# A change to a kernel

A Trainium2 kernel in raw Bass. Each change is traced through the code before it is run; then its result is given, and at the end why.

## The inputs

From the reference program:

~~~python
D_MODEL = 1024
BATCH = 1
SEQ = 256
DEPTH = 2
DEC_BATCH = 8
DEC_SEQ = 1
PAST_LEN = 1024
PAGE_SIZE = 128
N_EVEN = (DEPTH + 1) // 2
N_ODD = DEPTH // 2
H_A = 8
HD_A = 64
GDN_CONV = 4
GDN_CHUNK = 64
H_B = 8
DK_B = 64
DV_B = 64
HGRN_CHUNK = 32
H_C = 8
HD_C = 64
MOBA_BLOCK = 256
MOBA_TOPK = 3
MOBA_QBLOCK = 64
N_BUCKETS = 32
MAX_DISTANCE = 128
S5_GROUPS = 32
S5_GROUP_CH = 16
S5_STATE = 64
N_MEM = 256
MEM_H = 4
MEM_HD = 128
D_FF = 2816
FFN_CONV = 3
EPS = 1e-6
EV_IN = 4 * H_A * HD_A + 2 * H_A + H_B * (2 * DK_B + 2 * DV_B)
OD_IN = 3 * H_C * HD_C + S5_GROUPS * S5_GROUP_CH
EV_OUT = H_A * HD_A + H_B * DV_B
OD_OUT = H_C * HD_C + S5_GROUPS * S5_GROUP_CH
kernel_name = 'hybrid_gdn_hgrn2_moba_s5_decoder_step'
~~~

The reference program's inputs, by name, type and shape:

~~~text
x_prompt: float32 [1, 256, 1024]
x_sample: float32 [8, 1, 1024]
state_gdn_conv: float32 [1, 8, 3, 1536]
state_gdn: float32 [1, 8, 8, 64, 64]
state_hgrn: float32 [1, 8, 8, 64, 64]
cache_moba_k: float32 [1, 80, 128, 8, 64]
cache_moba_v: float32 [1, 80, 128, 8, 64]
state_s5_re: float32 [1, 8, 32, 64]
state_s5_im: float32 [1, 8, 32, 64]
cache_mem_k: float32 [2, 8, 256, 4, 128]
cache_mem_v: float32 [2, 8, 256, 4, 128]
state_ffn_conv: float32 [2, 8, 2, 2816]
page_table: int32 [8, 8]
mem_prompt: float32 [1, 256, 1024]
rel_bias: float32 [32, 8]
hgrn_lb_raw: float32 [3, 512]
norm_mix: float32 [2, 1024]
norm_mem: float32 [2, 1024]
norm_memkv: float32 [2, 1024]
norm_ffn: float32 [2, 1024]
mem_wq: float32 [2, 1024, 512]
mem_wkv: float32 [2, 1024, 1024]
mem_gq: float32 [2, 128]
mem_gk: float32 [2, 128]
mem_wo: float32 [2, 512, 1024]
ffn_w_gu: float32 [2, 1024, 5632]
ffn_conv_w: float32 [2, 3, 2816]
ffn_conv_b: float32 [2, 2816]
ffn_w_down: float32 [2, 2816, 1024]
ev_w_in: float32 [1, 1024, 4112]
ev_w_out: float32 [1, 1024, 1024]
gdn_conv_w: float32 [1, 4, 1536]
gdn_A_log: float32 [1, 8]
gdn_dt_bias: float32 [1, 8]
gdn_norm: float32 [1, 64]
hgrn_norm: float32 [1, 64]
od_w_in: float32 [1, 1024, 2048]
od_w_out: float32 [1, 1024, 1024]
moba_gq: float32 [1, 64]
moba_gk: float32 [1, 64]
s5_A_re: float32 [1, 32, 64]
s5_A_im: float32 [1, 32, 64]
s5_log_dt: float32 [1, 32]
s5_B_re: float32 [1, 32, 64, 16]
s5_B_im: float32 [1, 32, 64, 16]
s5_C_re: float32 [1, 32, 16, 64]
s5_C_im: float32 [1, 32, 16, 64]
s5_D: float32 [1, 32, 16]
s5_glu_w: float32 [1, 512, 1024]
~~~

## The kernel

This version passes the check below. Parts that the changes do not touch are left out, as marked.

~~~python
import math
from contextlib import ExitStack
import numpy as np
import concourse.bass as bass
from concourse import mybir
F32 = mybir.dt.float32
I32 = mybir.dt.int32
R32 = mybir.dt.float32r
ALU = mybir.AluOpType
ACT = mybir.ActivationFunctionType
AX = mybir.AxisListType.X
D = 1024
KC = D // 128
L = 256
NS = 8
T = L + NS
H = 8
HC = 4
HD = 64
CHK = 128
NCH = L // CHK
HCK = 32
MH = 4
NM = 256
DFF = 2816
FT = DFF // 128
PAGES = 8
POOL_PAGES = 80
NT = 16
# ... lines 30 to 34 left out
SLOTS = 4
SLOTW = FT * 128
# ... lines 37 to 92 left out
def make_plan():
    order, slots, slot_of = [], [], {}
    used = [0]
    def lin(name, tiles, per_slot, cols, first=0, after=None):
        for m in range(first, tiles):
            if m % per_slot == 0:
                slots.append(("w", name, m // per_slot, cols, None))
            slot_of[(name, m)] = len(slots) - 1
            order.append(("lin", name, m))
            slots[-1] = slots[-1][:4] + (("lin", name, m),)
            if after:
                after(m)
# ... lines 105 to 109 left out
        slot_of[(name, i)] = len(slots) - 1
# ... lines 111 to 145 left out
    order.append(("ss", "mix", 0))
# ... lines 147 to 153 left out
    G4 = [(t, par) for t in range(NCH) for par in range(2)]
    for g in G4:
        order.append(("KK", g))
    for g in G4:
        order.append(("X1", g))
    for l in range(1, LEV):
        for g in G4:
            order.append(("T1", l, g))
        for g in G4:
# ... lines 163 to 165 left out
    for n in ("TL", "WL"):
        for g in G4:
# ... lines 168 to 170 left out
            order.extend([("ks", 0), ("ks", 1)])
        order.extend([("u", t), ("o", t, 0), ("o", t, 1), ("S", "gdn", t)])
    lin("ev_in_b", 4, 2, 2048)
    for i in range(HC):
        order.append(("su", "gdn", i))
    lin("ev_in_b", 8, 2, 2048, 4)
# ... lines 177 to 182 stand in the diff
        order.append(("att", g))
    for k in range(L // HCK):
# ... lines 185 to 198 stand in the diff
    order.append(("bx",))
    lin("od_in", 16, 2, 2048, 8, lambda m: order.append(("hn", "moba", m - 8)))
    order.extend([("vt", 0), ("vt", 1), ("bs", 0), ("bs", 1)])
    def pages(i, part):
        if (i, part) == (2, 0):
# ... lines 204 to 226 left out
    order.extend([("s5y", 3), ("sx", "moba")])
    lin("glu", 8, 4, 2048)
    lin("od_out", 4, 2, 2048)
    order.append(("ss", "memkv", 1))
    lin("od_out", KC, 2, 2048, 4)
    memory(1)
    ffn(1)
    return order, slots, slot_of
def build(nc, A):
    order, slots, slot_of = make_plan()
# ... lines 237 to 245 left out
    slot_value, seen = [], [0] * SLOTS
    for s, (kind, _, _, _, _) in enumerate(slots):
        seen[s % SLOTS] += 16 * (4 if kind == "page" else 1)
        slot_value.append(seen[s % SLOTS])
    with ExitStack() as ctx:
# ... lines 251 to 256 left out
        def sem(name):
            return ctx.enter_context(nc.semaphore(name))
        banks = [ctx.enter_context(nc.psum_tensor(f"bank{i}", [128, 512], F32)) for i in range(NBANK)]
        def bank(key):
            return banks[no[key] % NBANK]
# ... lines 262 to 266 left out
        ring, ring_r = split_sb("ring", [128, SLOTS, SLOTW])
# ... lines 268 to 270 left out
        mix, mix_r = split_sb("mix", [128, KC, T])
        oT = sb("oT", [128, HC, T])
# ... lines 273 to 288 left out
        WORK = 22600
        work, work_r = split_sb("work", [128, WORK])
        def place(at, *dims, of=None):
            n = int(np.prod(dims))
            assert at + n <= WORK, (at, n)
            v = (work if of is None else of)[:, at:at + n]
            if len(dims) == 2:
                v = v.rearrange("p (a b) -> p a b", a=dims[0])
            if len(dims) == 3:
                v = v.rearrange("p (a b c) -> p a b c", a=dims[0], b=dims[1])
            if len(dims) == 4:
                v = v.rearrange("p (a b c d) -> p a b c d", a=dims[0], b=dims[1], c=dims[2])
            return v, at + n
# ... lines 302 to 307 left out
        ident, ones, bd = cst("ident"), cst("ones"), cst("bd")
# ... lines 309 to 317 left out
        psum_full = sem("psum_full")
        psum_free = [sem(f"psum_free{i}") for i in range(NBANK)]
        ring_full = [sem(f"ring_full{i}") for i in range(SLOTS)]
        con2_in = sem("con2_in")
        (con_in, vec_in, x_in, pages_in, hist_in, memx_in, sgs_in, shs_in, fh_in, s5_in, bias_in) = [
            sem(n) for n in ("con_in", "vec_in", "x_in", "pages_in", "hist_in", "memx_in", "sgs_in", "shs_in",
                             "fh_in", "s5_in", "bias_in")]
        act_step, dve_step, pool_step = sem("act_step"), sem("dve_step"), sem("pool_step")
        msq_ready, pages_used = sem("msq_ready"), sem("pages_used")
        sq_ready, r_ready, h_ready = sem("sq_ready"), sem("r_ready"), sem("h_ready")
        dt_ready, gate_min, gate_written = sem("dt_ready"), sem("gate_min"), sem("gate_written")
        sum_ready, x2_in, h_normed, zg_ready = [sem(n) for n in ("sum_ready", "x2_in", "h_normed", "zg_ready")]
        hsq_ready, hr_ready, hn_done = sem("hsq_ready"), sem("hr_ready"), sem("hn_done")
        mix_ready, stored, sgs_out = sem("mix_ready"), sem("stored"), sem("sgs_out")
        pads_ready, lb_step, gate_rows, conv_done, silu_done = [
            sem(n) for n in ("pads_ready", "lb_step", "gate_rows", "conv_done", "silu_done")]
# ... lines 334 to 341 stand in the diff
            sem(n) for n in ("fpads", "fconv_done", "fsilu_done", "fcopy_done")]
        wh_ready, wl_ready, xh_ready, xl_ready, ah_ready, al_ready, sq_used = [
            sem(n) for n in ("wh_ready", "wl_ready", "xh_ready", "xl_ready", "ah_ready", "al_ready", "sq_used")]
        bx_stored, qk_ready = sem("bx_stored"), sem("qk_ready")
        s5_par, s5_turned, s5_g, s5_end, s5_prod, s5_hs, s5_mats = [
            sem(n) for n in ("s5_par", "s5_turned", "s5_g", "s5_end", "s5_prod", "s5_hs", "s5_mats")]
        eps_ready, relb_ready, s5_gl2 = [sem(n) for n in ("eps_ready", "relb_ready", "s5_gl2")]
        hg_stored, mem_stored, ffn_stored, kv_stored = [
            sem(n) for n in ("hg_stored", "mem_stored", "ffn_stored", "kv_stored")]
        def full(eng, key):
            eng.wait_ge(psum_full, no[key] + 1)
        def drained(eng, key):
            eng.wait_ge(psum_free[no[key] % NBANK], no[key] // NBANK + 1)
        def drain(ins, key):
            return ins.then_inc(psum_free[no[key] % NBANK], 1)
# ... lines 357 to 363 left out
        norms = [k[1:] for k in order if k[0] == "ss"]
        xnorms = [n for n in norms if n[0] != "memkv"]
        hnorms = [n for n in norms if n[0] != "ffn"]
        square_of = lambda m: (hsq[:, 0, :], hsq[:, 1, :], tmp[:, 0, :], tmp[:, 1, :])[(m - 1) % 3 + 1 if m else 0]
        NORM_G = {"mix": "norm_mix", "memkv": "norm_memkv", "mem": "norm_mem", "ffn": "norm_ffn"}
        G4 = [(t, p) for t in range(NCH) for p in range(2)]
# ... lines 370 to 382 left out
        ws1, _ = place(e - 2048, HC, NS, HD)
        gs, _ = place(e, 5, T)
        xx, _ = place(e, 4, 256)
        ws2, e = place(e, HC, NS, HD)
# ... lines 387 to 391 left out
        zg, _ = place(WORK - HC * T, HC, T)
        mt, e2 = place(0, 4, 256)
        moff, _ = place(e2, 4, 256)
        sgs, _ = place(0, HC, NS, HD)
        flat = "p a b -> p (a b)"
        xw = sq[:, :, :].rearrange(flat)[:, 0:2048].rearrange("p (g n) -> p g n", g=4)
        t1, xt = [mix[:, :, :].rearrange(flat)[:, at:at + 1024].rearrange("p (g n) -> p g n", g=4)
                  for at in (0, 1024)]
        KB, BK, QE, VB, KE, QKD, XX = [3204 + 12 * T + n for n in (0, 4 * T, 8 * T, 12 * T, 16 * T, 16 * T + 3072,
                                                                   16 * T + 5120)]
        zq, _ = place(KB, HC, T)
        zh, _ = place(BK, HC, T)
        zi, _ = place(QE, HC, T)
        zf, _ = place(KE, HC, T)
        zk, e = place(KE + 4 * T, HC, T)
        fl, e = place(e, HC, L // HCK)
        assert e <= QKD
        lf, _ = place(VB, HC, L)
# ... lines 410 to 415 stand in the diff
        hws2, _ = place(3204, HC, NS, HD)
        hkt, e = place(e, NCH, 512)
        assert e <= KB
        SH = [place(QKD + 256 * (k % 8), HC, HD)[0] for k in range(8)]
# ... lines 420 to 427 stand in the diff
        msb, e = place(e, 2, 512)
        mpt, e = place(e, 2, 512)
        mqz, e = place(e, MH, NS, 32)
        mpm, e = place(e, 2, NM)
        mps, e = place(e, 4, 4, MH)
# ... lines 433 to 436 left out
        act_, _ = place(0, FT, T)
# ... lines 438 to 456 left out
        spt, _ = place(e - 1024, 4, 4, 4, H)
        ssc, e = place(e, 2, 1024)
        kz, _ = place(e - 1024, HC, NS, 32)
        tb5, _ = place(e - 1024, 2, NT, 32)
# ... lines 461 to 502 left out
        def _(sp):
            early = CON["neg"]
            sp.dma_start(vec[:, :], A["vec"]).then_inc(vec_in, 16)
            sp.dma_start(x[:, 0:4, :], A["x"][:, 0:4, :]).then_inc(x_in, 16)
            sp.dma_start(x[:, 4:KC, :], A["x"][:, 4:KC, :]).then_inc(x2_in, 16)
            sp.dma_start(con[:, 0:early], A["con"][:, 0:early]).then_inc(con_in, 16)
            for s, (kind, name, i, w, _) in s_slots:
                if s == SLOTS:
                    sp.dma_start(con[:, early:], A["con"][:, early:]).then_inc(con2_in, 16)
                    sp.dma_start(pages[:, :], A["pages"]).then_inc(pages_in, 16)
# ... lines 513 to 527 left out
                if kind == "w":
                    sp.dma_start(dst, A[name][i]).then_inc(ring_full[s % SLOTS], 16)
                    continue
                pool = A["pool_k"] if name == "pk" else A["pool_v"]
                for j, page in enumerate(numbers):
                    sp.dma_start(dst[:, 512 * j:512 * (j + 1)].unsqueeze(1),
                                 pool[bass.ds(page, 1)].rearrange("a p n -> p a n")).then_inc(ring_full[s % SLOTS], 16)
        @block.gpsimd
        def _(pool):
            step = Steps(pool, pool_step)
            stores = [0]
            def store(dst, src, done=None):
                pool.dma_start(dst, src).then_inc(done or stored, 16)
                if not done:
                    stores[0] += 1
# ... lines 543 to 545 left out
            pool.dma_start(ch[:, :, :], A["gconv"]).then_inc(hist_in, 16)
# ... lines 547 to 552 left out
            store(A["o_gconv"], cvo[:, :, :])
# ... lines 554 to 556 left out
            full(pool, ("ss", "mix", 0))
# ... lines 558 to 560 left out
            for gi, g in enumerate(G4):
                drained(pool, ("Z", LEV - 1, g))
                nc.gpsimd.tensor_copy(block_of(xw, gi, 1, 1), half_of(xt, gi, 1)).then_inc(xt_wide, 1)
            full(pool, ("TL", G4[3]))
            pool.dma_start(sgs, A["sgs"]).then_inc(sgs_in, 16)
            drained(pool, ("S", "gdn", NCH - 1))
            store(A["o_gdn"], sg[:, :, :])
            pool.wait_ge(sgs_in, 16)
            pool.wait_ge(w_ready, 1)
            nc.gpsimd.tensor_tensor(sgs, sgs, egc[:, :, 1:9].unsqueeze(3).broadcast_to([128, HC, NS, HD]),
                                    ALU.mult).then_inc(sdec_ready, 1)
            pool.wait_ge(sst_ready, 4)
            pool.dma_start(A["o_sgs"], sgs).then_inc(sgs_out, 16)
            pool.wait_ge(sgs_out, 16)
            full(pool, ("sO", "gdn"))
            pool.dma_start(shs, A["shs"]).then_inc(shs_in, 16)
            nc.gpsimd.memset(attb, 0.0).then_inc(att_zero, 1)
            for m in range(4, 8):
                drained(pool, ("lin", "ev_in_b", m))
            pool.wait_ge(exp_ready, 4)
            pool.wait_ge(fk_ready, HC)
            nc.gpsimd.tensor_copy(fl, qin[:, :, HCK - 1::HCK]).then_inc(hg_pool, 1)
# ... lines 583 to 589 stand in the diff
            drained(pool, ("lin", "ev_in_b", 11))
            nc.gpsimd.tensor_tensor(hws2, cst("i2", 64).unsqueeze(1).unsqueeze(1).broadcast_to([128, HC, NS, HD]),
                                    zi[:, :, L:T].unsqueeze(3).broadcast_to([128, HC, NS, HD]),
                                    ALU.mult).then_inc(w_ready, 1)
            drained(pool, ("kv", 7))
            store(A["o_hgrn"], SH[0], hg_stored)
            pool.wait_ge(sst_ready, 8)
            store(A["o_shs"], shs, hg_stored)
            def memory_io(l):
                full(pool, ("lin", "ev_in_b", 15) if l == 0 else ("sx", "moba"))
                pool.dma_start(h[:, :, 0:NM], A["memx"]).then_inc(memx_in, 16)
                pool.wait_ge(hn_done, hn_no[(f"memk{l}", MH - 1)] + 1)
                store(A["o_memk"][l], mk, mem_stored)
                drained(pool, ("lin", f"memv{l}", MH - 1))
                store(A["o_memv"][l], mv, mem_stored)
            def ffn_rows(l):
                full(pool, ("lin", f"wo{l}", KC - 1))
                nc.gpsimd.memset(gb[:, :, 0:2], 0.0).then_inc(fpads, 1)
                pool.dma_start(fh, A["fh"][l]).then_inc(fh_in, 16)
                pool.wait_ge(fh_in, 16 * (l + 1))
# ... lines 610 to 620 left out
                store(A["o_ffn"][l], fo, ffn_stored)
            memory_io(0)
            ffn_rows(0)
            full(pool, ("ss", "mix", 1))
            pool.dma_start(s5b, A["s5b"]).then_inc(s5_in, 16)
            pool.dma_start(s5c, A["s5c"]).then_inc(s5_in, 16)
            pool.wait_ge(ffn_stored, 16)
            pool.dma_start(s5bt, A["s5bt"]).then_inc(s5_in, 16)
            drained(pool, ("bx",))
            pool.dma_start(A["bias_x"], bxs).then_inc(bx_stored, 16)
            full(pool, ("lin", "od_in", 15))
            pool.dma_start(s5h, A["s5h"]).then_inc(s5_in, 16)
            pool.wait_ge(hn_done, hn_no[("moba", 7)] + 1)
            store(A["o_k"], zo[:, 4:8, :], kv_stored)
            drained(pool, ("lin", "od_in", 11))
            store(A["o_v"], zo[:, 8:12, :], kv_stored)
# ... lines 637 to 641 left out
            store(A["o_s5"], s5o[:, :, :, :])
# ... lines 643 to 649 left out
        def _(act):
# ... lines 651 to 662 left out
            def norm(i):
                kind, l = norms[i]
                w = NM if kind == "memkv" else T
                key = ("ss", kind, l)
                log_exp_tables()
                full(act, key)
                if seen["hn"]:
                    act.wait_ge(hr_ready, seen["hn"])
                seen["norm"] += 1
                f(lnb[:, 0, 0:w], bank(key)[:, 0:w], ACT.Ln, scale=1.0 / D, bias=epsc).then_inc(
                    psum_free[no[key] % NBANK], 1)
                drained(act, key)
                f(rs[:, 0:w], lnb[:, 0, 0:w], ACT.Exp, scale=-0.5).then_inc(r_ready, 1)
# ... lines 676 to 687 left out
            def hn_square(name, i, w, src):
                if i >= 2:
                    full(act, ("hn", name, i - 2))
                f(hsq[:, (hn_no[(name, 0)] + i) % 2, 0:w], src, ACT.Square).then_inc(hsq_ready, 1)
            def hn_roots(name, i, w, mean):
# ... lines 693 to 695 left out
                act.wait_ge(r_ready, seen["norm"])
# ... lines 697 to 717 left out
            def copy_out(key, dst, src):
                full(act, key)
                drain(f(dst, src, ACT.Copy), key)
            def samples_out(name, dst, nh, meanwhile=None):
                n = 2 if nh == MH else 4
                act.wait_ge(qz_ready, ["mem0", "moba", "mem1"].index(name) * 2 + 2)
# ... lines 724 to 811 left out
            def o_copy(key, p, at, t):
                full(act, key)
                drain(f(oT[64 * p:64 * p + 64, :, t * 128:(t + 1) * 128],
                        blocks(key, 4, 64 * p, 64 * p + 64), ACT.Copy), key)
            def so_copy(name):
                copy_out(("sO", name), oT[:, :, L:T], bank(("sO", name))[:, 0:32].rearrange("p (c s) -> p c s", c=HC))
# ... lines 818 to 821 left out
            def in_b(m):
                key = ("lin", "ev_in_b", m)
                b = bank(key)[:, 0:T]
                full(act, key)
                if m < 4:
                    f(zf[:, m, :], b, ACT.Sigmoid)
                    drain(f(zk[:, m, :], b, ACT.Sigmoid, scale=-1.0), key)
                elif m < 8:
                    drain(f(zq[:, m - 4, :], b, ACT.Silu), key)
                elif m < 12:
                    drain(f(zi[:, m - 8, :], b, ACT.Copy), key)
# ... lines 833 to 837 left out
            act.wait_ge(fk_ready, HC)
            f(lf, zf[:, :, 0:L], ACT.Ln).then_inc(lf_ready, 1)
            so_copy("gdn")
            for m in range(8, 12):
                in_b(m)
            act.wait_ge(dec_ready, 2)
            f(qx, d1, ACT.Exp).then_inc(exp_ready, 1)
            act.wait_ge(exp_ready, 1)
            f(kx, d1, ACT.Exp, scale=-1.0).then_inc(exp_ready, 1)
            f(qin, bcs, ACT.Exp).then_inc(exp_ready, 1)
            f(ko, d2, ACT.Exp).then_inc(exp_ready, 1)
            def out_rows(name):
                def src(i):
                    drained(act, ("sO", name))
                    return oT[:, i, :]
                return src
            headnorm("gdn", HC, T, 1.0 / HD, out_rows("gdn"), lambda i: in_b(12 + i))
            for t in range(NCH):
                copy_out(("htk", t), hkt[:, t, :], bank(("htk", t))[:, :])
                copy_out(("htv", t), hvt[:, t, :], bank(("htv", t))[:, :])
# ... lines 858 to 874 stand in the diff
                def key_rows(i):
                    drained(act, ("lin", f"memk{l}", i))
                    return mk[:, i, :]
                headnorm(f"memk{l}", MH, NM, 1.0 / 128, key_rows,
                         lambda m: copy_out(("lin", f"memv{l}", m), mv[:, m, :],
                                            bank(("lin", f"memv{l}", m))[:, 0:NM]))
# ... lines 881 to 891 left out
                def probs(i):
                    if i in (2, 4):
                        g = i // 2 - 1
                        key = ("sc", name, g)
                        act.wait_ge(mx_ready, MXN[name] + g + 1)
                        drain(f(mpm[:, g, :], bank(key)[:, 0:NM], ACT.Exp, bias=msm[:, g, 1:2], scale=128 ** -0.5,
                                accum_out=msm[:, g, 2:3]), key)
                attend(name, MH, 128, probs)
# ... lines 900 to 905 stand in the diff
            def weights_high(l, n):
                k = FFN_SLOTS * l + n
                s_ = split_slots[k]
                act.wait_ge(ring_full[s_ % SLOTS], slot_value[s_])
                if k >= 2:
                    full(act, slots[split_slots[k - 2]][4])
                w = slots[s_][3]
                f(w_hi[:, k % 2, 0:w], ring[:, s_ % SLOTS, 0:w], ACT.Copy).then_inc(wh_ready, 1)
            def ffn(l):
                n_ = norms.index(("ffn", l))
                norm(n_)
# ... lines 917 to 944 left out
            norm(norms.index(("mix", 1)))
# ... lines 946 to 1000 left out
            act.wait_ge(kv_stored, 32)
# ... lines 1002 to 1004 left out
            drained(act, ("sx", "moba"))
# ... lines 1006 to 1016 left out
        def _(pe):
            at = [0]
            def begin(key):
                assert order[at[0]] == key, (order[at[0]], key)
                if at[0] >= NBANK:
                    pe.wait_ge(psum_free[at[0] % NBANK], at[0] // NBANK)
                return bank(key)
            def end(ins):
                ins.then_inc(psum_full, 1)
                at[0] += 1
            def mm(out, lhsT, rhs, start=True, stop=True):
                return nc.tensor.matmul(out, lhsT, rhs, start=start, stop=stop, skip_group_check=True)
            def tr(out, in_):
                return nc.tensor.transpose(out, in_, ident)
            def norm(i):
                kind, l = norms[i]
                w = NM if kind == "memkv" else T
                b = begin(("ss", kind, l))
                total = {"memkv": mh[:, 0, :], "ffn": square_of(0)}.get(kind, sq[:, 0, 0:w])
                pe.wait_ge(sum_ready, i + 1)
                end(mm(b[:, 0:w], ones, total))
            def hready(i):
                n = hnorms.index(norms[i])
                return lambda k: pe.wait_ge(h_ready, KC * n + k + 1)
            def open_(key):
                assert at[0] <= no[key] < at[0] + NBANK
                if no[key] >= NBANK:
                    pe.wait_ge(psum_free[no[key] % NBANK], no[key] // NBANK)
                return bank(key)
            def close(ins, key):
                assert order[at[0]] == key
                end(ins)
            def slot(name, i):
                n = slot_of[(name, i)]
                pe.wait_ge(ring_full[n % SLOTS], slot_value[n])
                return ring[:, n % SLOTS, :]
            def slot_done(ins, name, i):
                last = slots[slot_of[(name, i)]][4]
                if last[0] == "used":
                    ins.then_inc(pages_used, 1)
                else:
                    close(ins, last)
            def lin(name, m, kc, per_slot, src, w, ready=None):
                b = begin(("lin", name, m))
                s = slot_of[(name, m)]
                if m % per_slot == 0:
                    pe.wait_ge(ring_full[s % SLOTS], slot_value[s])
                for k in range(kc):
                    if ready and m == 0:
                        ready(k)
# ... lines 1067 to 1072 stand in the diff
                n = split_no[s]
                if m % per_slot == 0:
                    pe.wait_ge(wl_ready, n + 1)
                for k in range(kc):
                    if m == 0:
                        ready(k)
                    o = ((m % per_slot) * kc + k) * 128
                    wh, wl = w_hi[:, n % 2, o:o + 128], ring_r[:, s % SLOTS, o:o + 128]
# ... lines 1081 to 1083 left out
                end(ins)
            def hn(name, i, w, lhsT):
                j = hn_no[(name, i)]
                b = begin(("hn", name, i))
                pe.wait_ge(hsq_ready, j + 1)
                end(mm(b[:, 0:w], lhsT, hsq[:, j % 2, 0:w]))
            def transposes(key, srcs):
                b = begin(key)
                for j, v in enumerate(srcs):
                    ins = tr(b[:, 128 * j:128 * (j + 1)], v)
                end(ins)
            def attend(name, n, hd, q, k, vt, between):
                pbuf, ptb = att_buf[name]
                for i in range(n + 2):
                    if i < n:
                        b = begin(("S", name, i))
# ... lines 1100 to 1103 left out
                        end(ins)
                    between(i, 0)
                    if 0 <= i - 1 < n:
                        b = begin(("PT", name, i - 1))
# ... lines 1108 to 1112 left out
                        end(ins)
# ... lines 1114 to 1123 left out
            def state_update(name, w2, n):
                pe.wait_ge(w_ready, n)
                for c in range(HC):
                    b = begin(("su", name, c))
                    end(mm(b[:, :], bd, w2[:, c, :, :].rearrange("p s v -> p (s v)")))
            def state_out(name, st, q, n):
                pe.wait_ge(sst_ready, 4 * n)
                b = begin(("sO", name))
                for c in range(HC):
                    for s in range(NS):
                        for p in range(2):
                            ps = slice(64 * p, 64 * p + 64)
                            ins = mm(b[ps, c * NS + s:c * NS + s + 1], st[ps, c, s, :], q[ps, c, L + s:L + s + 1])
                end(ins)
# ... lines 1138 to 1176 left out
            def head_products(name, v, t):
                ts = slice(t * 128, (t + 1) * 128)
                b = [open_((name, (t, p))) for p in range(2)]
                for c in range(HC):
                    for p in range(2):
                        ps = slice(64 * p, 64 * p + 64)
# ... lines 1183 to 1235 left out
            for t in range(NCH):
                ts = slice(t * 128, (t + 1) * 128)
                if t:
                    drained(pe, ("S", "gdn", t - 1))
                    b = [open_(("ks", p)) for p in range(2)]
                    for c in range(HC):
                        for p in range(2):
                            ps = slice(64 * p, 64 * p + 64)
                            ins = mm(b[p][:, c * 64:(c + 1) * 64], bk[ps, c, ts], sg[ps, c, :])
                            if c == HC - 1:
                                close(ins, ("ks", p))
                    drained(pe, ("ks", 1))
                b = begin(("u", t))
                for hh_ in range(H):
                    cs = slice(hh_ * 64, (hh_ + 1) * 64)
                    ins = mm(b[:, cs], blk(xw, 2 * t + hh_ % 2, hh_ // 2), (rhst if t else vbtok[:, 0, :])[:, cs])
                end(ins)
                drained(pe, ("u", t))
                b = [open_(("o", t, p)) for p in range(2)]
                pp = [(p, slice(64 * p, 64 * p + 64)) for p in range(2)]
                for c in range(HC):
                    cs = slice(c * 128, (c + 1) * 128)
                    if t:
                        for p, ps in pp:
                            mm(b[p][ps, cs], sg[ps, c, :], qe[ps, c, ts], True, False)
                    for p, ps in pp:
                        hh_ = 2 * c + p
                        ins = mm(b[p][ps, cs], utok[:, hh_ * 64:(hh_ + 1) * 64], blk(qkd, 2 * t + p, c), t == 0, True)
                        if c == HC - 1:
                            close(ins, ("o", t, p))
                b = begin(("S", "gdn", t))
                for hh_ in range(H):
                    ps, cs = slice(64 * (hh_ % 2), 64 * (hh_ % 2) + 64), slice(hh_ * 64, (hh_ + 1) * 64)
                    ins = mm(b[ps, (hh_ // 2) * 64:(hh_ // 2 + 1) * 64], ketok[:, t, cs], utok[:, cs])
                end(ins)
            pe.wait_ge(h_normed, 1)
            for m in range(4):
                lin("ev_in_b", m, KC, 2, h, T)
            state_update("gdn", ws2, 2)
            for m in range(4, 8):
                lin("ev_in_b", m, KC, 2, h, T)
            state_out("gdn", sgs, qkv, 1)
            for m in range(8, 16):
# ... lines 1279 to 1284 stand in the diff
                ts = slice(t * 128, (t + 1) * 128)
                transposes(("htk", t), [ko[:, c, ts] for c in range(HC)])
                drained(pe, ("lin", "ev_in_b", 11))
                transposes(("htv", t), [zi[:, c, ts] for c in range(HC)])
            for t in range(NCH):
                ts = slice(t * 128, (t + 1) * 128)
                b = [open_(("att", (t, p))) for p in range(2)]
                for c in range(HC):
                    for p in range(2):
                        ps = slice(64 * p, 64 * p + 64)
                        ins = mm(b[p][:, c * 128:(c + 1) * 128], kx[ps, c, ts], qx[ps, c, ts])
                        if c == HC - 1:
                            close(ins, ("att", (t, p)))
# ... lines 1298 to 1300 left out
            for k in range(L // HCK):
                t, r = k // 4, k % 4
                rs_ = slice(32 * r, 32 * r + 32)
                b = begin(("kv", k))
                for hh_ in range(H):
                    ps, cs = slice(64 * (hh_ % 2), 64 * (hh_ % 2) + 64), slice(hh_ * 64, (hh_ + 1) * 64)
                    ins = mm(b[ps, (hh_ // 2) * 64:(hh_ // 2 + 1) * 64], hkt[rs_, t, cs], hvt[rs_, t, cs])
                end(ins)
            for t in range(NCH):
                drained(pe, ("kv", 4 * t + 2))
                b = [open_(("ho", (t, p))) for p in range(2)]
                pp = [(p, slice(64 * p, 64 * p + 64)) for p in range(2)]
                for p in range(2):
                    drained(pe, ("att", (t, p)))
                for c in range(HC):
                    for p, ps in pp:
                        hh_ = 2 * c + p
                        mm(b[p][ps, c * 128:(c + 1) * 128], hvt[:, t, hh_ * 64:(hh_ + 1) * 64],
                           blk(attb, 2 * t + p, c), True, False)
                    for r in range(4):
                        k = 4 * t + r
                        if k:
                            for p, ps in pp:
                                ins = mm(b[p][ps, c * 128 + 32 * r:c * 128 + 32 * r + 32], SH[k][ps, c, :],
# ... lines 1325 to 1338 stand in the diff
                    lin(f"memk{l}", m, KC, 2, mh, NM, hready(i))
                norm(i + 1)
                for m in range(MH):
                    lin(f"memv{l}", m, KC, 2, mh, NM)
                    hn(f"memk{l}", m, NM, ones)
# ... lines 1344 to 1355 left out
                def keys(i, part):
                    if part or i >= 4 or i % 2 == 0:
                        return
                    b = open_(("sc", name, i // 2))
# ... lines 1360 to 1362 left out
                    for hh_ in range(MH):
                        for j in range(4):
                            o = (j % 2) * 1024 + hh_ * 256
                            ins = mm(b[32 * j:32 * j + 32, 0:NM], mqz[:, hh_, 2 * i - 2 + j, :],
                                     r[j // 2][:, o:o + NM], hh_ == 0, hh_ == MH - 1)
                            if hh_ == MH - 1 and j % 2:
                                slot_done(ins, f"ck{l}", i - 1 + j // 2)
                attend(name, MH, 128, mq, mk, mvt, keys)
                b = begin(("pt", name, 0))
# ... lines 1372 to 1375 left out
                end(ins)
# ... lines 1377 to 1398 left out
                drained(pe, ("sx", name))
# ... lines 1400 to 1517 left out
            for n in range(0, NT, 2):
                key = ("so", "moba", n // 4)
                b = open_(key) if n % 4 == 0 else bank(key)
# ... lines 1521 to 1533 left out
                if n < 4:
                    for j in (n, n + 1):
                        b5, js = begin(("s5s", j)), slice(32 * j, 32 * j + 32)
                        for c in range(HC):
                            for q in range(2):
                                o = (c * 2 + q) * NS
                                ins = mm(b5[:, o:o + NS], s5b[js, q, c, :], zo[js, 12 + c, L:T])
                        end(ins)
# ... lines 1542 to 1544 left out
            b = begin(("sx", "moba"))
# ... lines 1546 to 1548 left out
            for p in range(2):
                ps = slice(64 * p, 64 * p + 64)
                for c in range(HC):
                    for g in range(2):
                        hh_ = 2 * c + p
                        mm(b[ps, 8 * c + 4 * g:8 * c + 4 * g + 4], osm[:, g, 64 * hh_:64 * hh_ + 64],
                           sel2[:, 0, g, 4 * hh_:4 * hh_ + 4])
                ins = mm(b[ps, 32:64], ones[:, 0:64],
                         sel2[:, 1].rearrange("p g (c b j) -> p b c g j", c=HC, b=2)[:, p])
            end(ins)
            for m in range(8):
# ... lines 1560 to 1569 stand in the diff
            memory(1)
            ffn(1)
            assert at[0] == len(order)
        @block.vector
        def _(dve):
            step = Steps(dve, dve_step)
            V = nc.vector
            def tt(out, a, b, op):
                return V.tensor_tensor(out, a, b, op)
            def stt(out, a, s, b, op0, op1):
                return V.scalar_tensor_tensor(out, a, s, b, op0, op1)
            def norm(i):
                kind, l = norms[i]
                w = NM if kind == "memkv" else T
                dst = mh if kind == "memkv" else h
                src = h if kind == "memkv" else x
                dve.wait_ge(r_ready, i + 1)
                for k in range(KC):
                    stt(dst[:, k, 0:w], src[:, k, 0:w], col(NORM_G[kind], KC * l + k), rs[:, 0:w],
                        ALU.mult, ALU.mult).then_inc(h_ready, 1)
# ... lines 1590 to 1594 left out
            def sum_square(i, m):
                kind, l = norms[i]
                if m == 0:
                    return
                if kind == "memkv":
                    dve.wait_ge(msq_ready, KC * l + m + 1)
                    total, part = mh[:, 0, :], mh[:, m, :]
                else:
                    dve.wait_ge(sq_ready, KC * xnorms.index((kind, l)) + m + 1)
# ... lines 1604 to 1625 left out
            def headnorm(name, n, w, src, gain, dst, after=None):
                base = hn_no[(name, 0)]
                for i in (range(n) if isinstance(n, int) else n):
                    dve.wait_ge(hr_ready, base + i + 1)
                    stt(dst(i), src(i), gain(i), hr[:, (base + i) % 2, 0:w], ALU.mult, ALU.mult).then_inc(hn_done, 1)
# ... lines 1631 to 1633 left out
            def attend(name, n, hd, scale, after):
                pbuf, _ = att_buf[name]
# ... lines 1636 to 1679 left out
            dt0, lrd, th, k0, r_s, r_c = [par[:, i, :] for i in range(6)]
# ... lines 1681 to 1859 left out
            bc4 = lambda v: v.unsqueeze(3).broadcast_to([128, HC, NS, HD])
            bc3 = lambda v: v.unsqueeze(2).broadcast_to([128, NS, HD])
            def state_update(name, w1, st, k, n):
                for c in range(HC):
                    key = ("su", name, c)
                    full(dve, key)
                    drain(tt(w1[:, c], bank(key)[:, :].rearrange("p (s v) -> p s v", s=NS), bc3(k[:, c, L:T]),
                             ALU.mult), key)
                dve.wait_ge(sdec_ready, n)
                for c in range(HC):
                    drained(dve, ("su", name, c))
                    tt(st[:, c], st[:, c], w1[:, c], ALU.add).then_inc(sst_ready, 1)
# ... lines 1872 to 1874 left out
            step(tt(ws2, cst("i2", 64).unsqueeze(1).unsqueeze(1).broadcast_to([128, HC, NS, HD]),
                    bc4(vb[:, :, L:T]), ALU.mult))
            tt(ws2, ws2, ws1, ALU.subtract).then_inc(w_ready, 1)
            def gated(gate, at):
                def after(i):
                    tt(mix[:, at + i, :], tmp[:, i % 2, :], gate[:, i, :], ALU.mult).then_inc(mix_ready, 1)
                return after
            for c in range(HC):
                drained(dve, ("lin", "ev_in_b", c))
                V.tensor_scalar(zk[:, c, :], zk[:, c, :], lbt[:, 4, c:c + 1], None, ALU.mult)
                V.tensor_scalar(zf[:, c, :], zf[:, c, :], lbt[:, 4, c:c + 1], lbt[:, 3, c:c + 1],
                                ALU.mult, ALU.add).then_inc(fk_ready, 1)
            state_update("gdn", ws1, sgs, qkv[:, 4:8, :], 1)
            dve.wait_ge(lf_ready, 1)
# ... lines 1889 to 1894 left out
            tt(ch4(d1), b4, b4[:, :, mid:mid + 1].broadcast_to([128, 32, HCK]), ALU.subtract).then_inc(dec_ready, 1)
            tt(ch4(d2), b4[:, :, end_:end_ + 1].broadcast_to([128, 32, HCK]), b4, ALU.subtract).then_inc(dec_ready, 1)
            dve.wait_ge(exp_ready, 2)
            for m in range(HC, 2 * HC):
                drained(dve, ("lin", "ev_in_b", m))
# ... lines 1900 to 1908 stand in the diff
                drain(V.copy_predicated(attb[:, gi, :].rearrange("p (n k) -> p n k", n=4),
                                        four(cst("cmask").bitcast(I32)),
                                        blocks(("att", g))), ("att", g))
            dve.wait_ge(hg_pool, 1)
            for k in range(8):
                key = ("kv", k)
                full(dve, key)
                kv = bank(key)[:, 0:256].rearrange("p (c v) -> p c v", c=HC)
                nxt = SH[(k + 1) % 8]
                if k:
                    drained(dve, ("kv", k - 1))
                    step(tt(nxt, SH[k], fl[:, :, k:k + 1].broadcast_to([128, HC, HD]), ALU.mult))
# ... lines 1921 to 1927 stand in the diff
                kv = norms.index(("memkv", l))
                for m in range(4):
                    residual(name, (m,))
                    sum_square(kv, 2 * m)
                    sum_square(kv, 2 * m + 1)
                norm(kv)
                sum_square(kv + 1, 1)
                sum_square(kv + 1, 2)
                for m in range(4, KC):
                    residual(name, (m,))
# ... lines 1938 to 1943 stand in the diff
                         lambda i: mk[:, i, :])
                headnorm(f"memq{l}", MH, T, lambda i: mq[:, i, :], lambda i: col("mem_gq", l),
                         lambda i: mq[:, i, :])
                step(V.memset(mqz, 0.0))
                for hh_ in range(MH):
# ... lines 1949 to 1952 left out
                def maxima(i):
                    if i in (2, 4):
# ... lines 1955 to 1957 left out
                        step(V.tensor_reduce(msm[:, g, 0:1], bank(key)[:, 0:NM], AX, ALU.max))
# ... lines 1959 to 1967 left out
                full(dve, ("sx", name))
                drain(V.tensor_copy(mix[:, 0:4, L:T], bank(("sx", name))[:, 0:32].rearrange("p (h s) -> p h s", h=MH)),
                      ("sx", name))
# ... lines 1971 to 1973 left out
            def weights_low(l, n):
# ... lines 1975 to 1978 left out
                tt(ring_r[:, s_ % SLOTS, 0:w], ring[:, s_ % SLOTS, 0:w], w_hi[:, k % 2, 0:w].bitcast(F32),
                   ALU.subtract).then_inc(wl_ready, 1)
            def ffn(l):
                dve.wait_ge(fpads, l + 1)
                dve.wait_ge(r_ready, norms.index(("ffn", l)) + 1)
# ... lines 1984 to 2033 left out
            dve.wait_ge(r_ready, norms.index(("mix", 1)) + 1)
# ... lines 2035 to 2084 left out
            for c in range(HC):
                for p in range(2):
                    ps = slice(64 * p, 64 * p + 64)
# ... lines 2088 to 2178 left out
            def sample_states():
                for j in range(4):
                    full(dve, ("s5s", j))
                    src = bank(("s5s", j))[:, 0:64].rearrange("p (c q s) -> p q c s", c=HC, q=2)
# ... lines 2183 to 2242 left out
            ob, pb = [b[:, 32 * i:32 * i + 32].rearrange("p (c s) -> p c s", c=HC) for i in range(2)]
            step(tt(w, vs, pb, ALU.mult))
            drain(tt(mix[:, 0:4, L:T], w, ob, ALU.add), ("sx", "moba"))
            drained(dve, ("sx", "moba"))
# ... lines 2247 to 2261 left out
            for c in range(HC):
# ... lines 2263 to 2265 left out
                drain(tt(mix[:, 4 + c, :], bank(key)[:, 0:T], tmp[:, c % 2, :], ALU.mult), key)
# ... lines 2267 to 2356 left out
def kernel(**inputs):
# ... lines 2358 to 2360 left out
    arrays, A = {}, {}
    for name, a in layout(inputs).items():
        arrays[f"in_{name}"] = a
        A[name] = nc.dram_tensor(f"in_{name}", a.shape, mybir.dt.from_np(a.dtype), kind="ExternalInput").ap()
    for name, shape in _OUT.items():
        A[name] = nc.dram_tensor(f"out_{name}", shape, F32, kind="ExternalOutput").ap()
    A["bias_x"] = nc.dram_tensor("bias_x", (8, 512), F32, kind="Internal").ap()
# ... lines 2368 to 2389 left out
~~~

## The check

Each version is built for the chip and then run in the instruction-level simulator with its race detector on. The run must end, and the outputs must be finite and agree with the reference within bounds. A version can fail by a data race, a semaphore race, a deadlock, NaN or inf, wrong values, a read of memory that it has not written, or a refusal by the build. The simulator fills memory that was never written with NaN and refuses most reads of bytes that still belong to an earlier tile.

## Change 1, to the kernel above

~~~diff
--- before.py
+++ after.py
@@ -177,6 +177,7 @@
     order.append(("sO", "gdn"))
     lin("ev_in_b", 12, 2, 2048, 8)
     lin("ev_in_b", 16, 2, 2048, 12, lambda m: order.append(("hn", "gdn", m - 12)))
+    order.append(("sO", "hgrn"))
     for t in range(NCH):
         order.extend([("htk", t), ("htv", t)])
     for g in G4:
@@ -185,14 +186,13 @@
         order.append(("kv", k))
     for g in G4:
         order.append(("ho", g))
-    for i in range(HC):
-        order.append(("su", "hgrn", i))
-    order.append(("sO", "hgrn"))
     for c in range(HC):
         order.append(("hn", "hgrn", c))
     lin("ev_out", 4, 2, 2048)
     order.append(("ss", "memkv", 0))
     lin("ev_out", KC, 2, 2048, 4)
+    for i in range(HC):
+        order.append(("su", "hgrn", i))
     memory(0)
     ffn(0)
     lin("od_in", 8, 2, 2048, after=lambda m: m or order.append(("ss", "mix", 1)))
@@ -334,8 +334,8 @@
         cvo_ready, xt_ready, xt_clear, xt_wide = [
             sem(n) for n in ("cvo_ready", "xt_ready", "xt_clear", "xt_wide")]
         w_ready, sdec_ready, sst_ready = sem("w_ready"), sem("sdec_ready"), sem("sst_ready")
-        fk_ready, lf_ready, dec_ready, exp_ready, hg_dve, hg_pool, att_zero = [
-            sem(n) for n in ("fk_ready", "lf_ready", "dec_ready", "exp_ready", "hg_dve", "hg_pool", "att_zero")]
+        fk_ready, lf_ready, dec_ready, exp_ready, hg_dve, hg_pool, att_zero, hq_ready = [
+            sem(n) for n in ("fk_ready", "lf_ready", "dec_ready", "exp_ready", "hg_dve", "hg_pool", "att_zero", "hq_ready")]
         smax_ready, p_exp, p_ready = [sem(n) for n in ("smax_ready", "p_exp", "p_ready")]
         mx_ready, pp_ready, sel_ready, qz_ready = [sem(n) for n in ("mx_ready", "pp_ready", "sel_ready", "qz_ready")]
         fpads, fconv_done, fsilu_done, fcopy_done = [
@@ -410,6 +410,8 @@
         bcs, _ = place(2048, HC, L)
         d1, e = place(XX + 2048, HC, L)
         d2, e = place(e, HC, L)
+        qfs, e = place(e, HC, NS)
+        qks, e = place(e, HC, NS)
         assert e <= WORK - HC * T, e
         qx, kx, qin, ko = lf, d1, bcs, d2
         attb, e = place(3204, 4, 512)
@@ -420,8 +422,8 @@
         hvt, _ = place(XX, NCH, 512)
         hws1, _ = place(XX, HC, NS, HD)
         shs, _ = place(0, HC, NS, HD)
-        mh, e = place(0, KC, NM)
-        mk, e = place(e, MH, NM)
+        mh, _ = place(XX + 2048, KC, NM)
+        mk, e = place(2048, MH, NM)
         mv, e = place(e, MH, NM)
         mvt, e = place(e, 2, 512)
         mq, e = place(e, MH, T)
@@ -583,7 +585,7 @@
             pool.wait_ge(hg_pool, 1)
             nc.gpsimd.tensor_tensor(ko, ko, zk[:, :, 0:L], ALU.mult).then_inc(hg_pool, 1)
             nc.gpsimd.tensor_tensor(qin, qin, zq[:, :, 0:L], ALU.mult).then_inc(hg_pool, 1)
-            pool.wait_ge(shs_in, 16)
+            full(pool, ("sO", "hgrn"))
             nc.gpsimd.tensor_tensor(shs, shs, zf[:, :, L:T].unsqueeze(3).broadcast_to([128, HC, NS, HD]),
                                     ALU.mult).then_inc(sdec_ready, 1)
             full(pool, ("ho", G4[3]))
@@ -858,17 +860,19 @@
             act.wait_ge(mix_ready, HC)
             for t, p in G4:
                 o_copy(("ho", (t, p)), p, 0, t)
-            so_copy("hgrn")
+            for g in G4:
+                drained(act, ("ho", g))
             headnorm("hgrn", HC, T, 1.0 / HD, out_rows("hgrn"))
             def memory_norm(l):
                 act.wait_ge(memx_in, 16 * (l + 1))
-                act.wait_ge(hg_stored if l == 0 else kv_stored, 32)
                 for m in range(KC):
                     f(mh[:, m, :], h[:, m, 0:NM], ACT.Square).then_inc(msq_ready, 1)
                 norm(norms.index(("memkv", l)))
             memory_norm(0)
             squares("ev_out")
             def memory(l):
+                if l:
+                    act.wait_ge(kv_stored, 32)
                 for m in range(MH):
                     copy_out(("lin", f"memk{l}", m), mk[:, m, :], bank(("lin", f"memk{l}", m))[:, 0:NM])
                 norm(norms.index(("mem", l)))
@@ -900,6 +904,8 @@
                 copy_out(("pt", name, 0), mps, bank(("pt", name, 0))[:, :].rearrange(
                     "p (n j h) -> p n j h", n=4, j=4)[:, :, :, 0:MH])
                 samples_out(name, mos, MH)
+                if l == 0:
+                    act.wait_ge(hg_stored, 32)
                 weights_high(l, 0)
                 weights_high(l, 1)
                 split_x(f"wo{l}", l, range(KC))
@@ -1067,6 +1073,17 @@
                     o = ((m % per_slot) * kc + k) * 128
                     ins = mm(b[:, 0:w], ring[:, s % SLOTS, o:o + 128], src[:, k, 0:w], k == 0, k == kc - 1)
                 end(ins)
+            def half_product(name, m, k0, src, ready=None):
+                b = open_(("lin", name, m)) if k0 == 0 else bank(("lin", name, m))
+                s = slot_of[(name, m)]
+                pe.wait_ge(ring_full[s % SLOTS], slot_value[s])
+                for k in range(k0, k0 + 4):
+                    if ready and m == 0:
+                        ready(k)
+                    o = ((m % 2) * KC + k) * 128
+                    ins = mm(b[:, 0:T], ring[:, s % SLOTS, o:o + 128], src[:, k, 0:T], k == 0, k == KC - 1)
+                if k0:
+                    close(ins, ("lin", name, m))
             def lin3(name, m, kc, per_slot, hi, lo, ready):
                 b = begin(("lin", name, m))
                 s = slot_of[(name, m)]
@@ -1279,6 +1296,15 @@
                 lin("ev_in_b", m, KC, 2, h, T)
                 if m >= 12:
                     hn("gdn", m - 12, T, bd)
+            pe.wait_ge(hq_ready, 1)
+            pe.wait_ge(shs_in, 16)
+            b = begin(("sO", "hgrn"))
+            for c in range(HC):
+                for s in range(NS):
+                    for p in range(2):
+                        ps = slice(64 * p, 64 * p + 64)
+                        mm(b[ps, c * NS + s:c * NS + s + 1], shs[ps, c, s, :], qfs[ps, c, s:s + 1])
+            end(mm(b[:, 32:64], bd, qks.rearrange("p c s -> p (c s)")))
             pe.wait_ge(hg_dve, 2)
             pe.wait_ge(hg_pool, 3)
             for t in range(NCH):
@@ -1325,14 +1351,19 @@
                                          qin[ps, c, 32 * k:32 * k + 32], False, r == 3)
                                 if (c, r) == (HC - 1, 3):
                                     close(ins, ("ho", (t, p)))
-            state_update("hgrn", hws2, 3)
-            state_out("hgrn", shs, zq, 2)
+            pe.wait_ge(mix_ready, 4)
+            half_product("ev_out", 0, 0, mix)
             for c in range(HC):
                 hn("hgrn", c, T, bd)
-            for m in range(KC):
-                if m == 4:
-                    norm(norms.index(("memkv", 0)))
-                lin("ev_out", m, KC, 2, mix, T, lambda k: pe.wait_ge(mix_ready, k + 1))
+                if c % 2:
+                    half_product("ev_out", 1 + c // 2, 0, mix)
+            half_product("ev_out", 3, 0, mix)
+            for m in range(4):
+                half_product("ev_out", m, 4, mix, lambda k: pe.wait_ge(mix_ready, k + 1))
+            norm(norms.index(("memkv", 0)))
+            for m in range(4, KC):
+                lin("ev_out", m, KC, 2, mix, T)
+            state_update("hgrn", hws2, 3)
             def memory(l):
                 i = norms.index(("memkv", l))
                 for m in range(MH):
@@ -1560,10 +1591,14 @@
                 lin("glu", m, HC, 4, ygl, T, lambda k: pe.wait_ge(s5_gl2, k + 1))
             for j in range(H):
                 drained(pe, ("O", "moba", j))
+            drained(pe, ("sx", "moba"))
+            for m in range(2):
+                half_product("od_out", m, 0, mix)
             for c in range(HC):
                 drained(pe, ("lin", "glu", 2 * c))
-            drained(pe, ("sx", "moba"))
-            for m in range(KC):
+            for m in range(2):
+                half_product("od_out", m, 4, mix)
+            for m in range(2, KC):
                 if m == 4:
                     norm(norms.index(("memkv", 1)))
                 lin("od_out", m, KC, 2, mix, T)
@@ -1900,9 +1935,17 @@
             tt(qx, qx, zq[:, :, 0:L], ALU.mult).then_inc(hg_dve, 1)
             dve.wait_ge(fk_ready, HC)
             tt(kx, kx, zk[:, :, 0:L], ALU.mult).then_inc(hg_dve, 1)
+            tt(qfs, zq[:, :, L:T], zf[:, :, L:T], ALU.mult)
+            tt(qks, zq[:, :, L:T], zk[:, :, L:T], ALU.mult).then_inc(hq_ready, 1)
             dve.wait_ge(zg_ready, 4)
             headnorm("gdn", HC, T, lambda i: oT[:, i, :], lambda i: col("gdn_norm"), lambda i: tmp[:, i % 2, :],
                      gated(zg, 0))
+            drained(dve, ("lin", "ev_in_b", 11))
+            full(dve, ("sO", "hgrn"))
+            b = bank(("sO", "hgrn"))
+            ob, pb = [b[:, 32 * i:32 * i + 32].rearrange("p (c s) -> p c s", c=HC) for i in range(2)]
+            step(tt(qks, zi[:, :, L:T], pb, ALU.mult))
+            drain(tt(oT[:, :, L:T], qks, ob, ALU.add), ("sO", "hgrn"))
             dve.wait_ge(att_zero, 1)
             for gi, g in enumerate(G4):
                 full(dve, ("att", g))
@@ -1921,7 +1964,6 @@
                     drain(tt(nxt, nxt, kv, ALU.add), key)
                 else:
                     drain(V.tensor_copy(nxt, kv), key)
-            state_update("hgrn", hws1, shs, zk, 2)
             headnorm("hgrn", HC, T, lambda i: oT[:, i, :], lambda i: col("hgrn_norm"), lambda i: tmp[:, i % 2, :],
                      gated(zh, 4))
             def residual_summed(name, l):
@@ -1938,6 +1980,7 @@
                     sum_square(kv + 1, m - 1)
                 sum_square(kv + 1, KC - 1)
             residual_summed("ev_out", 0)
+            state_update("hgrn", hws1, shs, zk, 2)
             def memory(l):
                 norm(norms.index(("mem", l)))
                 headnorm(f"memk{l}", MH, NM, lambda i: mk[:, i, :], lambda i: col("mem_gk", l),
~~~

### Trace

1. The hunks, in the diff's order.
- Plan: `("sO", "hgrn")` moves up behind `("hn", "gdn", 3)`; the four `("su", "hgrn", i)` move behind `ev_out` tile 7.
- Semaphores: `hq_ready` is added.
- Placement: `qfs`, `qks` are placed behind `d2`.
- Placement: `mh` moves from 0 to `XX + 2048`; `mk` is pinned at 2048.
- Pool: the wait on `shs_in` becomes `full(pool, ("sO", "hgrn"))` before `shs` is decayed.
- ACT: `so_copy("hgrn")` becomes four `drained` waits; the `hg_stored`/`kv_stored` waits move out of `memory_norm`.
- ACT: `hg_stored` is waited on before `weights_high(0, 0)`.
- PE: `half_product` is added; the hgrn `sO` is computed from the undecayed `shs`, `qfs` and `qks`.
- PE: `ev_out` is split in halves around `hn`; `state_update("hgrn", hws2, 3)` runs after `ev_out`.
- PE: `od_out` tiles 0 and 1 are split.
- DVE: it writes `qfs`, `qks` and `oT[:, :, L:T]`; `state_update("hgrn", ...)` moves behind `residual_summed("ev_out", 0)`.

2. Does PE issue keys in plan order? After `lin` 8..15 with `hn("gdn", ...)`, PE begins `("sO", "hgrn")`, then htk/htv, att, kv, ho. Then come `hn` 0..3, `ev_out` 0..3, the memkv norm, `ev_out` 4..7, su 0..3. The plan lists the same, so the asserts in `begin` and `close` hold.

3. Does `open_` stay inside its window? Let hn hgrn 0 have index n. `ev_out` 0 is n+4 and opens at `at[0]` = n, a distance of 4. `ev_out` 1 opens after c = 1, at n+2, distance 3. `ev_out` 2 opens after c = 3, at n+4, distance 2; `ev_out` 3 also at n+4, distance 3. If `NBANK` is 8 (its line is left out; PSUM has 8 banks), all pass. The prior holders of these banks, n-4..n-1, are the four ho keys, drained by `o_copy`. The `hn` and half products use different banks, so `start` in one does not touch another's bits.

4. Do the new placements collide? With T = 264, `XX` = 3204 + 28·264 + 5120 = 15716. `d2` ends at 15716 + 4096 = 19812; `qfs` and `qks` add 32 each and end at 19876, below 22600 - 1056 = 21544. `mh` takes 17764..19812. It overlaps `d1`/`d2` (`kx`, `ko`), whose last PE reads precede ho. ACT writes `mh` only after the hgrn headnorm, which follows ho. `hws1` is 15716..17764 and stops where `mh` begins. `mk` at 2048 stays clear of `shs` at 0..2048. The layer-1 occupants of 17764..19812 stand in omitted lines.

5. Are `qfs` and `qks` written before PE reads them? DVE has waited for `ev_in_b` 4..7 to be drained (`zq`) and `fk_ready` at 4 (`zf`, `zk`). `qks` carries the `hq_ready` increment and follows `qfs` on DVE's queue, which the Trainium skill calls strict FIFO. PE waits on `hq_ready` 1 and `shs_in` 16. DVE overwrites `qks` only after `full(dve, ("sO", "hgrn"))`, and the `step` separates that write from the add reading it. This closes.

6. Is the output formula unchanged? State after the step is f·S + k·i, so q·state is (q·f)·S + i·Σ q·k. The columns 0..31 give the first and `bd` on `qks` gives the sum in 32..63. DVE adds them into `oT[:, :, L:T]`. Pool decays `shs` only after `full(pool, ("sO", "hgrn"))`, so PE reads it undecayed. Every column is started once. The values hold.

7. Does `oT` get a conflicting writer? DVE writes columns L:T after its own gdn headnorm; ACT's gdn squares precede that through `hr_ready`. `o_copy` writes columns below L. ACT's hgrn `out_rows` waits on `drained(act, ("sO", name))`. This closes.

8. What does moving the DVE state update do to its waiters? `state_update` gives `sst_ready` four increments: 4 after gdn, 8 after hgrn. Pool, unchanged, runs:
`drained(pool, ("kv", 7))`, `store(A["o_hgrn"], ...)`, `pool.wait_ge(sst_ready, 8)`, `store(A["o_shs"], ...)`, and only then calls `memory_io(0)`.
Inside it, `pool.dma_start(h[:, :, 0:NM], A["memx"]).then_inc(memx_in, 16)` is the load for layer 0. So `memx_in` reaches 16 only after `sst_ready` reaches 8.

9. Who needs `memx_in`? ACT's `memory_norm(0)` begins `act.wait_ge(memx_in, 16 * (l + 1))`, thus 16, and then issues the squares that increment `msq_ready`. With `memx_in` at 0, `msq_ready` stays at 0.

10. Who needs `msq_ready`? DVE now runs `residual_summed("ev_out", 0)` before the hgrn state update. First trip, m = 0: `residual(name, (0,))`, then `sum_square(kv, 0)` returns at once, then `sum_square(kv, 1)` executes `dve.wait_ge(msq_ready, KC * l + m + 1)` = 2. It stops there with `msq_ready` at 0. The later `state_update("hgrn", hws1, shs, zk, 2)` is never issued, so `sst_ready` stays at 4.

11. Is there a way out of the cycle? Pool waits for DVE (`sst_ready` 8), DVE for ACT (`msq_ready` 2), ACT for Pool (`memx_in` 16). Each engine runs its own program in order. In the version before, DVE's update stood ahead of the headnorm and residual, so `sst_ready` reached 8 without `msq_ready`. Could another line raise `memx_in`? The ACT wait is 16 per layer and `memory_io` supplies exactly 16 per call; no printed line elsewhere touches it. Could another increment raise `sst_ready`? Only `state_update` is printed as doing so, and the gdn wait of 4 matches its four. PE closes a second loop: `state_update("hgrn", hws2, 3)` sits after `norm(norms.index(("memkv", 0)))`, which needs `sum_ready` from the same stalled DVE sum.

12. The rest, briefly. Before `od_out`, PE waits on the drained O keys and `sx`, whose drains write mix rows 0..3, and takes glu rows later through `drained`; tiles 0 and 1 open at distances 0 and 1. The moved `hg_stored` wait covers ACT's weight split, far past the stall. The layer-1 home of `mh` rests on left-out lines and is never reached.

13. Weighing: the layout, the new operands and the `sO` rewrite close. The certain fault, on every schedule, is the three-engine cycle Pool → DVE → ACT → Pool, which comes in layer 0 before any memory work. No earlier race or illegal operand was found. The forecast is a deadlock.

Verdict before the run: it deadlocks (chance of passing: 3 in 100).

### Result

The version deadlocked.

~~~text
DeadlockException: Deadlock detected!
simulate(): machine quiescent with 18 timeline(s) still parked — deadlock:
  Core 0: ACT waits for PL, PL waits for DVE, DVE waits for ACT.
  Core 0: ACT is stuck at I-2825 
~~~

## Trying a fix

Steps 8 to 11 found this: the message's "ACT waits for PL, PL waits for DVE, DVE waits for ACT" is `memx_in` 16, `sst_ready` 8, `msq_ready` 2. Pool must issue layer 0's `memx` load before its `sst_ready` wait; DVE's moved update can then stay.

~~~diff
--- before.py
+++ after.py
@@ -596,9 +596,10 @@
             drained(pool, ("kv", 7))
             store(A["o_hgrn"], SH[0], hg_stored)
-            pool.wait_ge(sst_ready, 8)
-            store(A["o_shs"], shs, hg_stored)
             def memory_io(l):
                 full(pool, ("lin", "ev_in_b", 15) if l == 0 else ("sx", "moba"))
                 pool.dma_start(h[:, :, 0:NM], A["memx"]).then_inc(memx_in, 16)
+                if l == 0:
+                    pool.wait_ge(sst_ready, 8)
+                    store(A["o_shs"], shs, hg_stored)
                 pool.wait_ge(hn_done, hn_no[(f"memk{l}", MH - 1)] + 1)
                 store(A["o_memk"][l], mk, mem_stored)
~~~

The load now needs only `ev_in_b` 15, so ACT's squares, DVE's sums and PE's `su` keys can follow, and `sst_ready` reaches 8. The `shs` store still precedes ACT's `hg_stored` wait of 32, and `mk` starts at 2048, where `shs` ends. The counts of `memx_in` and `hg_stored` stay as they were. The remaining risk is layer 1, which the stall hid: the occupants of 17764..19812 stand in left-out lines. Chance of passing: 82 in 100.

The patched version passed the check.

The run confirms that moving layer 0's load ahead of the `sst_ready` wait cures the deadlock; it was not run on a chip. No part of the change is given up. The forecast's "needs only `ev_in_b` 15" is false: Pool still passes `drained(pool, ("kv", 7))` first. The forecast left layer 1 open because of left-out lines; this run passed it.

## Why change 1 failed

The rule comes from the code: each engine's stream stops at its own wait, so a load written behind a wait cannot feed work which that wait needs. Before the change, DVE's hgrn update stood ahead of the headnorm and the residual, and needed no memory square. A chip would hang as well: the Trainium skill's page on debugging hangs lists unsatisfiable semaphore waits as a cause (not run).

The trace in hindsight. The forecast of a deadlock was right, and steps 8 to 10 decided it. The semaphore values follow from the code, since the message prints none.

Step 6 has one false count: "Every column is started once". Columns 0 to 31 are each started twice, once for each `p` on its own 64 partitions; 32 to 63 are started once. Nothing is overwritten by that.

Step 3 rested on a guess of 8 for `NBANK`, and steps 4 and 12 on left-out lines. The patched version keeps the half products, the new placements and the early `sO`, so the check accepts these; the chip is not settled.

To carry over. When a state update is moved later on one engine, list every wait on its semaphore and what the waiting engine issues after that wait. Here a load behind Pool's `sst_ready` wait fed the very sums that had become earlier than the update.
